# A change to a kernel

A Trainium2 kernel in raw Bass. Each change is traced through the code before it is run; then its result is given, and at the end why.

## The inputs

From the reference program:

~~~python
D_MODEL = 1024
BATCH = 1
SEQ = 256
DEPTH = 2
DEC_BATCH = 8
DEC_SEQ = 8
PAST_LEN = 2048
PAGE_SIZE = 128
N_MEM = 256
D_A = 512
K_A = 31
D_B = 1024
K_B = 4
H_B = 8
BW_B = D_B // H_B
LRU_C = 8.0
D_C = 512
H_C = 4
DH_C = D_C // H_C
N_BRANCH = 3
D_IN = 2 * D_A + 2 * D_B + D_C + N_BRANCH * D_MODEL
SPLITS = (2 * D_A, 2 * D_A + D_B, 2 * D_A + 2 * D_B, 2 * D_A + 2 * D_B + D_C)
D_FF = 2816
N_EXPERTS = 8
TOP_K = 2
D_FF_E = 2816
N_DENSE = (DEPTH + 1) // 2
N_MOE = DEPTH // 2
ALPHA = (2.0 * DEPTH) ** 0.25
BETA = (8.0 * DEPTH) ** -0.25
LN_EPS = 1e-5
kernel_name = 'hybrid_conv_rglru_memxattn_decoder_step'
~~~

The reference program's inputs, by name, type and shape:

~~~text
x_prompt: float32 [1, 256, 1024]
x_sample: float32 [8, 8, 1024]
state_conv_a: float32 [2, 8, 30, 512]
state_conv_b: float32 [2, 8, 3, 1024]
state_rglru: float32 [2, 8, 1024]
cache_mem_k: float32 [2, 8, 256, 4, 128]
cache_mem_v: float32 [2, 8, 256, 4, 128]
mem_prompt: float32 [1, 256, 1024]
w_in: float32 [2, 1024, 6656]
b_in: float32 [2, 6656]
w_conv_a: float32 [2, 31, 512]
b_conv_a: float32 [2, 512]
ln_a_g: float32 [2, 512]
ln_a_b: float32 [2, 512]
w_a_out: float32 [2, 512, 1024]
w_conv_b: float32 [2, 4, 1024]
b_conv_b: float32 [2, 1024]
w_rg_a: float32 [2, 8, 128, 128]
b_rg_a: float32 [2, 1024]
w_rg_x: float32 [2, 8, 128, 128]
b_rg_x: float32 [2, 1024]
lru_lambda: float32 [2, 1024]
w_b_out: float32 [2, 1024, 1024]
w_mem_kv: float32 [2, 1024, 1024]
w_c_out: float32 [2, 512, 1024]
w_mix_out: float32 [2, 1024, 1024]
ln1_g: float32 [2, 1024]
ln1_b: float32 [2, 1024]
w_ff_gate: float32 [1, 1024, 2816]
w_ff_up: float32 [1, 1024, 2816]
w_ff_down: float32 [1, 2816, 1024]
w_router: float32 [1, 1024, 8]
b_router: float32 [1, 8]
w_e_gate: float32 [1, 8, 1024, 2816]
w_e_up: float32 [1, 8, 1024, 2816]
w_e_down: float32 [1, 8, 2816, 1024]
ln2_g: float32 [2, 1024]
ln2_b: float32 [2, 1024]
~~~

## The kernel

This version passes the check below. Parts that the changes do not touch are left out, as marked.

~~~python
from contextlib import ExitStack
import concourse.bass as bass
from concourse import mybir
F32 = mybir.dt.float32
F32R = mybir.dt.float32r
I32 = mybir.dt.int32
U32 = mybir.dt.uint32
ALU = mybir.AluOpType
ACT = mybir.ActivationFunctionType
AX = mybir.AxisListType
P = 128
DEPTH = 2
D = 1024
KT = D // P
SEQ, DEC, DSEQ = 256, 8, 8
# ... lines 16 to 25 left out
D_FF = 2816
FT = D_FF // P
NE = 8
CAP = T // 2
CAP_B = CAP - P
NO_ROW = 4096
# ... lines 32 to 36 left out
SLOTS = 6
# ... lines 38 to 42 left out
BANKS = 8
TURN = (2, 0, 1)
# ... lines 45 to 52 left out
for _name, _n in (("b_in", D_IN // P), ("w_conv_a", JA * K_A), ("b_conv_a", JA), ("ln_a_g", JA), ("ln_a_b", JA),
# ... lines 54 to 56 left out
    _c += _n
NCOL = _c
PAIR = 2 * UNIT
CHUNKS = [[2 * j, 2 * j + 1] for j in range(5)] + [[FT // 2 - 1]]
NJ = len(CHUNKS)
POSITIONS = []
for _j, _pairs in enumerate(CHUNKS):
    POSITIONS += [("gate", _f) for _f in _pairs] + [("up", _f) for _f in _pairs]
    POSITIONS += [("down", _f) for _f in (CHUNKS[_j - 1] if _j else [])]
POSITIONS += [("down", _f) for _f in CHUNKS[-1]]
NPOS = len(POSITIONS)
# ... lines 68 to 74 stand in the diff
XT_TILES = [(BANK_G, 0, 3), (BANK_X, 3, 3), (BANK_U, 6, 2)]
def unit_at(n):
    kind, f = POSITIONS[n]
    return {"gate": 4 * f, "up": 4 * f + 2, "down": 2 * FT + 2 * f}[kind]
def before_in_slot(m):
    q = m - 1
    while SLOT_OF[q % NPOS] != SLOT_OF[m % NPOS]:
        q -= 1
    return q
def fills_of(slot, n=NPOS):
    return sum(s == slot for s in SLOT_OF[:n])
assert len(SLOT_OF) == NPOS
assert all(m - before_in_slot(m) >= SPLIT_AHEAD for m in range(NPOS))
ZA_U, ZA_G, ZB, ZG, ZQ, ZM = 0, JA, 2 * JA, 2 * JA + JB, 2 * JA + 2 * JB, 2 * JA + 2 * JB + JC
class Tile:
    def __init__(self, bank, use):
        self.bank, self.use, self.done = bank, use, None
class Plan:
# ... lines 93 to 117 left out
    def rows(self, l, name, n_units):
# ... lines 119 to 122 left out
        for t in TURN:
            last = t == TURN[-1]
# ... lines 125 to 194 left out
def trunk(nc, x0, x0T, chan, rows, hist, stream, router_w, router_b, experts,
          y, o_a, o_b, o_h, o_k, o_v):
    plan = make_plan()
    n_units = plan.loop_unit
    assert stream.shape[0] == n_units
    with ExitStack() as ctx:
        sbuf_at = [SBUF_FIRST]
        def place(name, shape, at, dt=F32):
            return nc.alloc_sbuf_tensor_at(name, shape, dt, offset=at)
        def sb(name, shape, dt=F32):
# ... lines 205 to 207 left out
            at = sbuf_at[0]
# ... lines 209 to 211 left out
        def sem(name):
            return ctx.enter_context(nc.semaphore(name))
        psum = ctx.enter_context(nc.psum_tensor("psum", [P, BANKS, 512], F32))
# ... lines 215 to 223 left out
        lnp = sb("lnp", [P, 2, D])
# ... lines 225 to 237 left out
        values = sb("values", [P, 3, 2])
        gates = sb("gates", [P, 3, 2])
        rows_in = sb("rows_in", [P, 2], U32)
        rows_next = sb("rows_next", [P, 2], U32)
# ... lines 242 to 250 left out
        def cut(n, a=None):
            at = off[0]
# ... lines 253 to 261 left out
        def share(n, *names):
            at = arena_at + 4 * off[0]
# ... lines 264 to 301 left out
        hTh, hTl = cut_r("hTh", FT * T, FT), cut_r("hTl", FT * T, FT)
# ... lines 303 to 307 left out
        wph = place("wph", [P, E_RING, PAIR], arena_at, F32R)
        wpl = place("wpl", [P, E_RING, PAIR], arena_at + 4 * E_RING * PAIR, F32R)
        outs = arena[:, 0:6 * D].rearrange("p (t r c) -> p t r c", t=3, r=2)
        off[0] = 2 * E_RING * PAIR
# ... lines 312 to 319 left out
        off[0] = 2 * E_RING * PAIR
# ... lines 321 to 323 left out
        lg = cut(3 * NE, 3)
        top = cut(3 * 8, 3)
        topf = cut(3 * 2, 3)
        gate2 = cut(3 * 2, 3)
        den = cut(3)
        m1 = cut(3 * NE, 3)
        m2 = cut(3 * NE, 3)
        hit = cut(3 * NE, 3)
# ... lines 332 to 337 stand in the diff
        xT = place("xT", [P, KT, T], xtl_at)
        e_ring = place("e_ring", [P, E_RING, 2, UNIT], ring_at)
        eps_c = sb("eps_c", [P, 1])
        stats = sb("stats", [P, 3, 2, 6])
        mv = sb("mv", [P, 3, 4])
        lamw = sb("lamw", [P, 6, DEPTH, JB])
        topi = sb("topi", [P, 3, 8], U32)
        slot_full = [sem(f"slot_full{s}") for s in range(SLOTS)]
        e_full = [sem(f"e_full{s}") for s in range(E_RING)]
        hi_e, lo_e, mm_e = sem("hi_e"), sem("lo_e"), sem("mm_e")
        sig_done, gated_done, hid_done = sem("sig_done"), sem("gated_done"), sem("hid_done")
        ht_done, hth_done, htl_done = sem("ht_done"), sem("hth_done"), sem("htl_done")
        xt_done, xeh_done, xel_done = sem("xt_done"), sem("xeh_done"), sem("xel_done")
        idx_mm, idx_done, rows_landed = sem("idx_mm"), sem("idx_done"), sem("rows_landed")
# ... lines 352 to 403 left out
        def filled(eng, *key):
            eng.wait_ge(mm_done, plan.tiles[key].done)
# ... lines 406 to 414 left out
        def weights(eng, *key):
            u = plan.unit_of[key]
            slot_wait(eng, u)
            return ring[:, u % SLOTS, :]
        def slot_wait(eng, u):
            eng.wait_ge(slot_full[u % SLOTS], 16 * (u // SLOTS + 1))
# ... lines 421 to 425 left out
        def make_hi(act, u):
# ... lines 427 to 430 left out
            act.copy(wh[:, q % SPLITS, :], ring[:, u % SLOTS, :]).then_inc(hi_done, 1)
        def make_lo(pool, u):
            q = plan.split[u]
            pool.wait_ge(hi_done, q + 1)
            pool.tensor_tensor(wl[:, q % SPLITS, :], ring[:, u % SLOTS, :], wh[:, q % SPLITS, :].bitcast(F32),
                               ALU.subtract).then_inc(lo_done, 1)
        def near(u, step):
            return (plan.split[u] < sum(done <= step for done in split_steps) + AHEAD and
                    u < sum(done <= step for done in plan.unit_done) + 2 * AHEAD)
        def samp(v):
            return v.rearrange("p (b t) -> p b t", b=DEC)
        def seg_a(j, k, n):
            return ua[:, j, K_A - 1 + SEQ:LEN_A].rearrange("p (b s) -> p b s", b=DEC)[:, :, k:k + n]
        def seg_b(j, k, n):
            return zb[:, j, K_B - 1 + SEQ:LEN_B].rearrange("p (b s) -> p b s", b=DEC)[:, :, k:k + n]
        def col(l, name, n=0, w=1):
# ... lines 447 to 453 stand in the diff
            eng.wait_ge(e_full[r], i * (16 * fills_of(r)) + 16 * (wrap * fills_of(r) + fills_of(r, m % NPOS) + 1))
        def expert_hi(act, m, i=0):
            e_landed(act, m, i)
            if before_in_slot(m) >= 0 or m >= SPLIT_AHEAD:
                act.wait_ge(mm_e, i * NPOS + max(before_in_slot(m) + 1, 1))
            act.copy(wph[:, SLOT_OF[m % NPOS], :], ring_place(m).rearrange("p u c -> p (u c)")).then_inc(hi_e, 1)
        def expert_lo(dve, m, i=0):
            dve.wait_ge(hi_e, i * NPOS + (m + 1))
            s = SLOT_OF[m % NPOS]
            dve.tensor_tensor(wpl[:, s, :], ring_place(m).rearrange("p u c -> p (u c)"), wph[:, s, :].bitcast(F32),
                              ALU.subtract).then_inc(lo_e, 1)
        def used(eng, kind, f, i):
            eng.wait_ge(mm_e, i * NPOS + (AT[kind, f] + 1))
        def turns(eng, turn):
            eng.wait_ge(nv_ready, 1)
            nv = eng.value_load(nvi[0:1, 0:1], min_val=NE, max_val=2 * NE)
            with eng.Fori(0, nv) as i:
# ... lines 471 to 476 left out
        def layer_norm_std(act, n):
            act.wait_ge(eps_ready, 1)
            for m, t in enumerate(TURN):
# ... lines 480 to 484 left out
        def _(sp):
            for u in range(n_units):
                if u - SLOTS in plan.split:
                    sp.wait_ge(lo_done, plan.split[u - SLOTS] + 1)
                elif u - SLOTS in mem_units:
                    sp.wait_ge(meml_ready, mem_units.index(u - SLOTS) + 1)
                elif u >= SLOTS:
                    sp.wait_ge(mm_done, plan.unit_done[u - SLOTS])
                sp.dma_start(ring[:, u % SLOTS, :], stream[u]).then_inc(slot_full[u % SLOTS], 16)
            def load(m, e, i=0):
                first = e * (3 * FT) + unit_at(m % NPOS)
# ... lines 496 to 508 stand in the diff
                    sp.wait_ge(lo_e, i * NPOS + (before_in_slot(m) + 1))
                    load(m, e + 1 if m >= NPOS else e)
            def free_after(i):
                for m in range(NPOS, NPOS + SPLIT_AHEAD):
                    sp.wait_ge(lo_e, i * NPOS + before_in_slot(m) + 1)
                    sp.sem_inc(e_full[SLOT_OF[m % NPOS]], 16)
            with sp.Fori(0, NE - 1) as i:
                expert(i, i, LOAD_AHEAD + NPOS)
            expert(NE - 1, NE - 1, NPOS)
            sp.wait_ge(nv_ready, 1)
            nv = sp.value_load(nvi[0:1, 0:1], min_val=NE, max_val=2 * NE)
            with sp.If(nv > NE):
                for m in range(NPOS, NPOS + LOAD_AHEAD):
                    sp.wait_ge(lo_e, (NE - 1) * NPOS + before_in_slot(m) + 1)
                    load(m, 0)
                with sp.Fori(NE, 2 * NE - 1) as i:
                    expert(i, i - NE, LOAD_AHEAD + NPOS)
                expert(2 * NE - 1, NE - 1, NPOS)
                free_after(2 * NE - 1)
            with sp.Else():
                free_after(NE - 1)
            sp.wait_ge(lo_e, nv * NPOS + SPLIT_AHEAD)
            sp.wait_ge(mm_e, nv * NPOS)
            sp.wait_ge(out_moved, nv * 32 + 48)
            for t in TURN:
                for r in range(2):
                    sp.dma_start(outs[:, t, r, :], out_rows[T * r + TOK[t]:T * r + TOK[t] + P])\
                      .then_inc(out_landed[t], 16)
        @block.gpsimd
        def _(pool):
# ... lines 539 to 556 left out
            for l in range(DEPTH):
# ... lines 558 to 581 left out
                pool.dma_start(lnp[:], rows[l, 0:2].partition_broadcast(P)).then_inc(ln_in, 16)
# ... lines 583 to 619 left out
                if l < DEPTH - 1:
                    pool.dma_start(lnp[:], rows[l, 2:4].partition_broadcast(P)).then_inc(ln_in, 16)
# ... lines 622 to 624 left out
            def fetch(i):
                pool.wait_ge(idx_done, i + 1)
# ... lines 627 to 648 left out
            pool.dma_start(lnp[:], rows[DEPTH - 1, 2:4].partition_broadcast(P)).then_inc(ln_in, 16)
# ... lines 650 to 658 left out
        def _(act):
# ... lines 660 to 667 left out
            for k in range(KT):
                act.copy(xTh[:, k], cb[:, k]).then_inc(xth_ready, 1)
# ... lines 670 to 678 left out
            for l in range(DEPTH):
# ... lines 680 to 736 left out
                for n in range(H_C):
                    made(l, "o", n)
                    act.copy(oTh[:, n], bank(l, "o", n)[:, 0:T]).then_inc(oh_ready, 1)
# ... lines 740 to 748 left out
                for n in range(JA):
                    act.wait_ge(lna_done, JA * l + n + 1)
                    act.copy(sah[:, n], sa[:, n]).then_inc(sah_ready, 1)
# ... lines 752 to 778 left out
                for n in range(JB):
                    act.wait_ge(hg_ready, JB * l + n + 1)
                    act.copy(hgh[:, n], gg[:, n]).then_inc(hgh_ready, 1)
                for n in range(KT):
                    gates_of(1, n, "ya")
                for n in range(KT):
                    split_for(tile_of(l, "yb", n).done)
                    act.wait_ge(mg_ready, KT * l + n + 1)
                    act.copy(mgh[:, n], mg[:, n]).then_inc(mgh_ready, 1)
                split_for(tile_of(l, "mix", 0).done)
                layer_norm_std(act, 2 * l)
                if l % 2 == 0:
                    split_for(tile_of(l, "xt", 0).done)
                    for k in range(KT):
                        emptied(act, l, "xt", k)
                        act.copy(xTh[:, k], xaff[:, k % 3]).then_inc(xth_ready, 1)
                    for f in range(FT):
# ... lines 796 to 800 left out
                        if f:
                            split_for(tile_of(l, "u", f - 1).done)
                            emptied(act, l, "u", f - 1)
                            act.copy(hTh[:, f - 1], dh[:, (f - 1) % 2]).then_inc(dhh_ready, 1)
                    split_for(tile_of(l, "u", FT - 1).done)
                    emptied(act, l, "u", FT - 1)
                    act.copy(hTh[:, FT - 1], dh[:, (FT - 1) % 2]).then_inc(dhh_ready, 1)
                    split_for(tile_of(l, "down", 0).done)
                    layer_norm_std(act, 2 * l + 1)
                    for k in range(KT):
                        emptied(act, l, "xt2", k)
                        act.copy(xTh[:, k], xaff[:, k % 3]).then_inc(xth_ready, 1)
# ... lines 813 to 818 left out
            frees(act.copy(lgT[0:NE], bank("router")[0:NE, 0:T]), "router")
# ... lines 820 to 824 left out
            def rows_hi(i, n):
                b, k, nk = XT_TILES[n]
                act.wait_ge(xt_done, i * 3 + (n + 1))
                act.copy(xe[:, k:k + nk, HI], psum[:, b, 0:nk * CAP].rearrange("p (k c) -> p k c", k=nk))\
                   .then_inc(xeh_done, 1)
            for n in range(3):
                rows_hi(0, n)
            def turn(i, big):
                def gate_chunk(j):
                    w = 2 * P * len(CHUNKS[j])
                    used(act, "gate", CHUNKS[j][-1], i)
                    if j == 0:
                        act.wait_ge(out_moved, i * 32 + 48)
                    if big:
                        act.copy(gate_b[0:CAP_B, 0:w], psum[CAP_B:2 * CAP_B, BANK_X, 0:w])
                    act.activation(sg_e[:, 0:w], psum[:, BANK_G, 0:w], ACT.Sigmoid).then_inc(sig_done, 1)
                def up_chunk(j):
                    if big:
                        w = 2 * P * len(CHUNKS[j])
                        act.wait_ge(gated_done, i * NJ + (j + 1))
                        act.activation(sg_b[0:CAP_B, 0:w], gate_b[0:CAP_B, 0:w], ACT.Sigmoid)
                        used(act, "up", CHUNKS[j][-1], i)
                        act.copy(h_b[0:CAP_B, 0:w], psum[CAP_B:2 * CAP_B, BANK_X, 0:w])
                def hidden_hi(j):
# ... lines 849 to 876 stand in the diff
                    for c in range(2):
                        act.copy(ys_b[0:CAP_B, 512 * c:512 * c + 512], psum[CAP_B:2 * CAP_B, BANK_DB + c, :])
                for c in range(2):
                    act.copy(ys_a[:, 512 * c:512 * c + 512], psum[:, BANK_D + c, :]).then_inc(ys_done, 1)
            turns(act, turn)
            for m, t in enumerate(TURN):
                act.wait_ge(out_landed[t], 32)
                act.activation(outs[:, t, 0, :], outs[:, t, 0, :], ACT.Copy, scale=gates[:, t, 0:1])\
# ... lines 885 to 887 left out
        def _(dve):
# ... lines 889 to 893 left out
            def mac(out, in0, scalar, in1):
                return dve.scalar_tensor_tensor(out=out, in0=in0, scalar=scalar, in1=in1, op0=ALU.mult, op1=ALU.add)
            def over(v, n):
                return v.unsqueeze(1).to_broadcast([P, n, v.shape[-1]])
            def normalise(n, v):
# ... lines 899 to 901 left out
                for m, t in enumerate(TURN):
                    dve.wait_ge(bn_done, 6 * n + 2 * m + 2)
                    dve.bn_aggr(mv[:, t, 0:2], stats[:, t]).then_inc(var_ready, 1)
                for m, t in enumerate(TURN):
                    dve.wait_ge(std_ready, 3 * n + m + 1)
                    link(dve.reciprocal(mv[:, t, 2:3], mv[:, t, 2:3]))
                    dve.tensor_scalar(v[:, t, :], v[:, t, :], mv[:, t, 0:1], mv[:, t, 2:3],
                                      ALU.subtract, ALU.mult).then_inc(xn_ready, 1)
            def gain_bias(n, v):
                dve.wait_ge(xn_ready, 3 * (n + 1))
                dve.wait_ge(ln_in, 16 * (n + 1))
                for t in range(4):
                    if t < 3:
                        dve.tensor_tensor(v[:, t, :], v[:, t, :], lnp[:, 0, :], ALU.mult).then_inc(xg_ready, 1)
# ... lines 916 to 920 left out
            def turned_lo(l, name, ln, first):
                def low(k):
                    dve.wait_ge(xth_ready, first + k + 1)
                    dve.tensor_tensor(xTl[:, k], xaff[:, k % 3], xTh[:, k].bitcast(F32), ALU.subtract)\
                       .then_inc(xtl_ready, 1)
                for k in range(KT):
                    filled(dve, l, name, k)
                    if k >= 3:
                        dve.wait_ge(xtl_ready, first + k - 2)
# ... lines 930 to 944 left out
            def hidden_lo(f):
                dve.wait_ge(dhh_ready, f + 1)
                dve.tensor_tensor(hTl[:, f], dh[:, f % 2], hTh[:, f].bitcast(F32), ALU.subtract)\
                   .then_inc(dhl_ready, 1)
            for k in range(KT):
                dve.wait_ge(xth_ready, k + 1)
                dve.tensor_tensor(xTl[:, k], cb[:, k], xTh[:, k].bitcast(F32), ALU.subtract).then_inc(xtl_ready, 1)
# ... lines 952 to 971 left out
            for l in range(DEPTH):
# ... lines 973 to 989 left out
                for j in range(JA):
                    if j == 3:
                        for n, u in enumerate(mem_units[2 * l:2 * l + 2]):
                            dve.wait_ge(memh_ready, 2 * l + n + 1)
                            dve.tensor_tensor(meml[:, 4 * n:4 * n + 4].rearrange("p a b -> p (a b)"),
                                              ring[:, u % SLOTS, :],
                                              memh[:, 4 * n:4 * n + 4].rearrange("p a b -> p (a b)").bitcast(F32),
                                              ALU.subtract).then_inc(meml_ready, 1)
# ... lines 998 to 1001 left out
                    dve.scalar_tensor_tensor(out=ua[:, j, K_A - 1:K_A - 1 + SEQ], in0=z[:, 0:SEQ], scalar=b,
                                             in1=sg[:, j, 0:SEQ], op0=ALU.add, op1=ALU.mult).then_inc(glu_done, 1)
# ... lines 1004 to 1052 left out
                for j in range(JA):
                    dve.tensor_scalar(sa[:, j], ca[:, j], col(l, "ln_a_g", j), col(l, "ln_a_b", j),
                                      ALU.mult, ALU.add).then_inc(sa_lin, 1)
# ... lines 1056 to 1068 left out
                def add_gated(br, yk, n, done):
# ... lines 1070 to 1073 left out
                    dve.tensor_tensor(mg[:, n], mg[:, n], part[:, n % 2], ALU.add).then_inc(done, 1)
# ... lines 1075 to 1087 left out
                first = slice(SEQ, T, DSEQ)
# ... lines 1089 to 1092 left out
                dve.tensor_tensor_scan(cb.rearrange("p a b -> p (a b)"), aa.rearrange("p a b -> p (a b)"),
                                       ig_flat, 0.0, ALU.mult, ALU.add).then_inc(h_ready, 1)
# ... lines 1095 to 1121 left out
                if l % 2 == 0:
                    turned_lo(l, "xt", "ln1", KT)
                    gain_bias(2 * l, x)
                    for f in range(FT):
# ... lines 1126 to 1135 left out
                        if f:
                            hidden_lo(f - 1)
                    hidden_lo(FT - 1)
                    residual(l, "down")
                    normalise(2 * l + 1, x)
                    turned_lo(l, "xt2", "ln2", 2 * KT)
                    gain_bias(2 * l + 1, x)
            for k in range(KT):
                filled(dve, DEPTH - 1, "xt", k)
            gain_bias(2 * DEPTH - 2, x)
            for m in range(2):
                expert_lo(dve, m)
# ... lines 1148 to 1153 stand in the diff
            dve.wait_ge(const_ready, 6)
            dve.wait_ge(router_in, 32)
            filled(dve, "logits")
            for t in range(3):
                ins = dve.tensor_tensor(lg[:, t, :], bank("logits")[:, NE * t:NE * t + NE], brow, ALU.add)
            frees(ins, "logits")
            emptied(dve, "logits")
            for t in range(3):
                ins = dve.max(top[:, t, :], lg[:, t, :])
# ... lines 1163 to 1167 left out
            dve.tensor_tensor(gate2[:, :, 0:1], top[:, :, 1:2], top[:, :, 0:1], ALU.subtract).then_inc(top_ready, 1)
# ... lines 1169 to 1172 left out
            link(dve.tensor_tensor(hit[:], m1[:], m2[:], ALU.add))
            dve.memset(hit[0:DUP, 2, :], 0.0).then_inc(hit_ready, 1)
            dve.wait_ge(exp_ready, 1)
            link(dve.tensor_scalar(den[:], gate2[:, :, 1], 1.0, None, ALU.add))
# ... lines 1177 to 1179 left out
            for r in range(2):
                link(dve.tensor_scalar(rank[:, :, NE * r:NE * r + NE], m2[:], float(T), -float(NO_ROW),
                                       ALU.mult, ALU.add))
            for t in range(3):
                ins = dve.tensor_scalar(rank[:, t, 0:2 * NE], rank[:, t, 0:2 * NE], token[:, t:t + 1], None, ALU.add)
            link(ins)
            filled(dve, "pos")
            for t in range(3):
                dve.tensor_scalar(m1[:, t, :], bank("pos")[:, NE * t:NE * t + NE], 1.0, None, ALU.add)\
# ... lines 1189 to 1194 left out
            for r in range(2):
                link(dve.tensor_scalar(size[:, NE * r:NE * r + NE], count[:], float(P + CAP * r), None, ALU.is_gt))
            link(dve.tensor_scalar(nmax[:, 1:2], nmax[:, 0:1], float(CAP), float(NE), ALU.is_gt, ALU.mult))
            dve.tensor_scalar(nvi[:], nmax[:, 1:2], float(NE), None, ALU.add).then_inc(nv_ready, 1)
            for t in range(3):
                ins = dve.tensor_tensor(m1[:, t, :], m1[:, t, :], hit[:, t, :], ALU.mult)
            link(ins)
            for t in range(3):
                dve.tensor_scalar(slot[:, t, 0:NE], m1[:, t, :], -1.0, None, ALU.add)
                ins = dve.tensor_scalar(slot[:, t, NE:2 * NE], m1[:, t, :], -1.0 - CAP, None, ALU.add)
            link(ins)
            def choose(i):
                dve.tensor_copy(values[:, :, 0:1], token[:].unsqueeze(2))
                dve.tensor_copy(values[:, :, 1:2], rank[:, :, bass.ds(i, 1)])
# ... lines 1209 to 1220 stand in the diff
                dve.wait_ge(xeh_done, i * 3 + (n + 1))
                turned = psum[:, b, 0:nk * CAP].rearrange("p (k c) -> p k c", k=nk)
                dve.tensor_tensor(xe[:, k:k + nk, LO_B], turned[:, :, P:CAP], xe[:, k:k + nk, HI_B].bitcast(F32),
                                  ALU.subtract)
# ... lines 1225 to 1231 stand in the diff
                rows_lo(0, n)
            def turn(i, big):
                def gate_chunk(j):
                    w = 2 * P * len(CHUNKS[j])
                    dve.wait_ge(sig_done, i * NJ + (j + 1))
                    if big:
                        dve.tensor_tensor(gate_b[0:CAP_B, 0:w], psum[0:CAP_B, BANK_X, 0:w], gate_b[0:CAP_B, 0:w],
                                          ALU.add)
                    dve.tensor_tensor(sg_e[:, 0:w], psum[:, BANK_G, 0:w], sg_e[:, 0:w], ALU.mult)\
                       .then_inc(gated_done, 1)
                def up_chunk(j, m):
                    w = 2 * P * len(CHUNKS[j])
                    used(dve, "up", CHUNKS[j][-1], i)
                    dve.wait_ge(gated_done, i * NJ + (j + 1))
                    if big:
                        dve.wait_ge(hi_e, i * NPOS + (m + 1))
                        dve.tensor_tensor(gate_b[0:CAP_B, 0:w], gate_b[0:CAP_B, 0:w], sg_b[0:CAP_B, 0:w], ALU.mult)
                        dve.tensor_tensor(h_b[0:CAP_B, 0:w], psum[0:CAP_B, BANK_X, 0:w], h_b[0:CAP_B, 0:w], ALU.add)
                        expert_lo(dve, m, i)
                        dve.wait_ge(lo_e, i * NPOS + (m + 1))
                        dve.tensor_tensor(h_b[0:CAP_B, 0:w], h_b[0:CAP_B, 0:w], gate_b[0:CAP_B, 0:w], ALU.mult)
                    dve.tensor_tensor(h_e[:, 0:w], psum[:, BANK_U, 0:w], sg_e[:, 0:w], ALU.mult)\
                       .then_inc(hid_done, 1)
                def hidden_lo(j):
# ... lines 1256 to 1294 stand in the diff
                    for c in range(2):
                        dve.tensor_tensor(ys_b[0:CAP_B, 512 * c:512 * c + 512], psum[0:CAP_B, BANK_DB + c, :],
                                          ys_b[0:CAP_B, 512 * c:512 * c + 512], ALU.add)
                dve.memset(turn_end[:], 0.0).then_inc(turn_done, 1)
            turns(dve, turn)
            for m, t in enumerate(TURN):
                dve.wait_ge(out_scaled, m + 1)
                dve.scalar_tensor_tensor(out=x[:, t, :], in0=x[:, t, :], scalar=ALPHA, in1=outs[:, t, 0, :],
                                         op0=ALU.mult, op1=ALU.add).then_inc(out_first, 1)
# ... lines 1304 to 1310 left out
        def _(pe):
            def product(out, lhs, rhs, k, n, **kw):
                return pe.matmul(out, lhs, rhs, start=(k == 0), stop=(k == n - 1), **kw)
            def step(ins):
                ins.then_inc(mm_done, 1)
            def blocks(key, hi, lo, width, kt=KT, unit=None, turned=None):
                h, low = (v.rearrange("p (k n) -> p k n", n=P) for v in (unit or parts(pe, *key)))
                take(pe, *key)
                for k in range(kt):
# ... lines 1320 to 1322 left out
                    pe.matmul(out, h[:, k], hi[:, k], start=(k == 0), stop=False)
                    pe.matmul(out, h[:, k], lo[:, k], start=False, stop=False)
                    ins = pe.matmul(out, low[:, k], hi[:, k], start=False, stop=(k == kt - 1))
                step(ins)
            def rows_of(key, k, nk, hi, lo, tiles=6):
                h, low = parts(pe, *key)
# ... lines 1329 to 1331 left out
                for t in TURN:
                    r0 = TOK[t]
                    for c in range(2):
                        out, cs = bank(key[0], key[1], 2 * t + c), slice(512 * c, 512 * c + 512)
# ... lines 1336 to 1351 left out
            for l in range(DEPTH):
# ... lines 1353 to 1359 left out
                for c in range(4):
                    h, low = parts(pe, l, "v", c)
                    for m in range(2):
                        if c == 0:
                            take(pe, l, "v", m)
                        for k in (2 * c, 2 * c + 1):
                            out, cs = bank(l, "v", m), slice(512 * (k % 2), 512 * (k % 2) + 512)
# ... lines 1367 to 1422 left out
                for br, yk in BRANCHES:
# ... lines 1424 to 1443 left out
                    hi, lo = (oTh, oTl) if br == 2 else (sah, sal)
                    for n in range(KT):
                        if n % 2 == 0:
                            h, low = parts(pe, l, yk, n // 2)
# ... lines 1448 to 1462 left out
                if l % 2 == 0:
                    for f in range(0, FT, 2):
# ... lines 1465 to 1467 left out
                    for f in range(FT):
                        pe.wait_ge(dhl_ready, f + 1)
                        rows_of((l, "down", f), f, FT, hTh[:, f], hTl[:, f])
# ... lines 1471 to 1473 left out
            for k in range(KT):
                emptied(pe, DEPTH - 1, "xt", k)
                ins = product(bank("router")[0:NE, 0:T], wr[:, k], xT[:, k], k, KT)
# ... lines 1477 to 1479 left out
            for t, r0 in enumerate(TOK):
                ins = pe.transpose(bank("logits")[:, NE * t:NE * t + NE], lgT[0:NE, r0:r0 + P], ident[0:NE, 0:NE])
            step(ins)
            take(pe, "pos")
            pe.wait_ge(hit_ready, 1)
            for t in range(3):
                for s in range(t + 1):
                    product(bank("pos")[:, NE * t:NE * t + NE], (upper if s == t else ones)[:], hit[:, s], s, t + 1)
# ... lines 1488 to 1499 stand in the diff
                pe.wait_ge(rows_landed, i * 32 + 32)
                for k in range(k0, k0 + nk):
                    c = CAP * (k - k0)
                    pe.transpose(psum[:, b, c:c + P], rows_a[:, P * k:P * k + P], ident[:])
# ... lines 1504 to 1564 stand in the diff
                        for n in range(nf):
# ... lines 1566 to 1608 stand in the diff
    k, n = w.shape
    return w.reshape(k // P, P, n // P, P).transpose(2, 1, 0, 3).reshape(n // P, P, k)
def _halves(w):
    return w.reshape(4, P, 4, 2, P).transpose(2, 1, 3, 0, 4).reshape(4, P, UNIT)
def _ffn(gate, up, down):
    import numpy as np
    g, u = (_blocks(a).reshape(FT // 2, 2, P, UNIT) for a in (gate, up))
    return np.concatenate([np.concatenate([g, u], 1).reshape(2 * FT, P, UNIT), down.reshape(FT, P, UNIT)])
def _mix_units(a, l):
# ... lines 1618 to 1626 left out
    both = lambda x, y: np.stack([x, y], 1).reshape(-1, P, UNIT)
    gate = [win[ZM + KT * br:ZM + KT * br + KT] for br in range(3)]
    return np.concatenate([
        za, mem, win[ZQ:ZQ + JC], _blocks(kv[:, :D_C]), v, both(win[ZB:ZB + JB], ck), win[ZG:ZG + JB],
        both(cv, gate[2]), _halves(a["w_c_out"][l]), *rg, gate[0], _halves(a["w_a_out"][l]), gate[1],
# ... lines 1632 to 1672 left out
~~~

## The check

Each version is built for the chip and then run in the instruction-level simulator with its race detector on. The run must end, and the outputs must be finite and agree with the reference within bounds. A version can fail by a data race, a semaphore race, a deadlock, NaN or inf, wrong values, a read of memory that it has not written, or a refusal by the build. The simulator fills memory that was never written with NaN and refuses most reads of bytes that still belong to an earlier tile.

## Change 1, to the kernel above

~~~diff
--- before.py
+++ after.py
@@ -68,7 +68,9 @@
 HI_A, HI_B, LO_B, LO_A = slice(0, P), slice(P, CAP), slice(CAP, CAP + CAP_B), slice(CAP + CAP_B, 2 * CAP)
 BOTH_B, HI = slice(P, CAP + CAP_B), slice(0, CAP)
 AT = {_key: _n for _n, _key in enumerate(POSITIONS)}
-SLOT_OF = [0, 1, 2, 3, 4, 5, 0, 1, 2, 3, 4, 0, 1, 2, 3, 4, 5, 0, 1, 2, 4, 5, 0, 1, 2, 3, 4, 5, 0, 2, 3, 4, 5]
+MID = 3 * len(CHUNKS[0])
+SLOT_OF = [1, 2, 3, 4] + (NJ - 2) * [0, 1, 2, 3, 4, 5] + [1, 2, 3, 0, 5]
+RING_ROW = {_s: _n for _n, _s in enumerate(dict.fromkeys(SLOT_OF))}
 E_RING = 6
 SPLIT_AHEAD, LOAD_AHEAD = 5, 10
 BANK_G, BANK_U, BANK_T, BANK_X, BANK_D, BANK_DB = 0, 1, 2, 3, 4, 6
@@ -332,6 +334,7 @@
         count = cut(NE)
         nmax = cut(2)
         rows_b = lnp[:, 0, :]
+        zero = lnp[0:32, 1, 3 * CAP:3 * CAP + 512]
         pick = lnp[:, 1, 0:3 * CAP].rearrange("p (t c) -> p t c", t=3)
         xe = place("xe", [P, KT, 2 * CAP], xth_at, F32R)
         hT = place("hT", [P, 2, 4, 2 * CAP], xtl_at, F32R)
@@ -447,7 +450,7 @@
             c = COL[name] + n
             return par[:, l, c:c + w]
         def ring_place(m):
-            r = SLOT_OF[m % NPOS]
+            r = RING_ROW[SLOT_OF[m % NPOS]]
             return e_ring[:, (n_units + 2 * r) % SLOTS // 2 if r < SLOTS // 2 else r]
         def e_landed(eng, m, i=0):
             r, wrap = SLOT_OF[m % NPOS], m // NPOS
@@ -496,13 +499,14 @@
                 sp.dma_start(ring_place(m), experts[bass.ds(first, 2)].rearrange("u p c -> p u c"))\
                   .then_inc(e_full[SLOT_OF[m % NPOS]], 16)
             for m in range(LOAD_AHEAD):
-                if m < SLOTS // 2:
-                    for u in (n_units - SLOTS + 2 * m, n_units - SLOTS + 2 * m + 1):
+                r = RING_ROW[SLOT_OF[m]]
+                if SLOT_OF[m] in SLOT_OF[:m]:
+                    sp.wait_ge(lo_e, before_in_slot(m) + 1)
+                elif r < SLOTS // 2:
+                    for u in (n_units - SLOTS + 2 * r, n_units - SLOTS + 2 * r + 1):
                         sp.wait_ge(lo_done, plan.split[u] + 1)
-                elif m < E_RING:
+                else:
                     sp.wait_ge(mm_done, split_steps[-1])
-                else:
-                    sp.wait_ge(lo_e, before_in_slot(m) + 1)
                 load(m, 0)
             def expert(i, e, last):
                 for m in range(LOAD_AHEAD, last):
@@ -849,28 +853,31 @@
                     nf = 2 * len(CHUNKS[j])
                     act.wait_ge(ht_done, i * NJ + (j + 1))
                     if big:
-                        act.copy(hT[:, j % 2, 0:nf, HI_B],
+                        act.copy(hT[:, j // (NJ - 1), 0:nf, HI_B],
                                  psum[:, BANK_U, 0:nf * CAP_B].rearrange("p (f c) -> p f c", f=nf))
-                    act.copy(hT[:, j % 2, 0:nf, HI_A], psum[:, BANK_T, 0:nf * P].rearrange("p (f c) -> p f c", f=nf))\
+                    act.copy(hT[:, j // (NJ - 1), 0:nf, HI_A], psum[:, BANK_T, 0:nf * P].rearrange("p (f c) -> p f c", f=nf))\
                        .then_inc(hth_done, 1)
                 for n, (kind, f) in enumerate(POSITIONS):
                     j = f // 2
                     ends = f == CHUNKS[j][-1]
                     if kind == "up" and ends:
                         up_chunk(j)
+                    if not big and kind == "gate" and j == NJ - 1:
+                        hidden_hi(j - 1)
                     expert_hi(act, n + SPLIT_AHEAD, i)
+                    if not big and kind == "gate" and not ends and j:
+                        hidden_hi(j - 1)
                     if kind == "gate" and ends:
                         gate_chunk(j)
-                    if n == AT["up", 1]:
+                    if big and n == AT["up", 1]:
                         hidden_hi(0)
-                    if kind == "down" and ends and j + 1 < NJ - 1:
+                    if big and kind == "down" and ends and j + 1 < NJ - 1:
                         hidden_hi(j + 1)
-                    if n == AT["up", FT // 2 - 1]:
-                        for k in range(2):
-                            rows_hi(i + 1, k)
                     if n == AT["down", CHUNKS[NJ - 2][0]]:
+                        rows_hi(i + 1, 0)
                         hidden_hi(NJ - 1)
                     if n == AT["down", CHUNKS[NJ - 2][-1]]:
+                        rows_hi(i + 1, 1)
                         rows_hi(i + 1, 2)
                 used(act, "down", FT // 2 - 1, i)
                 if big:
@@ -1148,6 +1155,7 @@
             dve.memset(slot[:], -1.0).then_inc(lg_zero, 1)
             dve.memset(rank[:], 0.0)
             dve.memset(ys_b, 0.0)
+            dve.memset(zero, 0.0)
             dve.memset(rows_in[:], 0)
             dve.memset(rows_next[:], 0)
             dve.wait_ge(lg_zero, 1)
@@ -1209,12 +1217,12 @@
                 for t in range(3):
                     dve.tensor_scalar(pick[:, t, :], iota[:], slot[:, t, bass.ds(i, 1)], None,
                                       ALU.is_equal).then_inc(pick_ready, 1)
-            def rows_chosen(i):
+            def rows_chosen(i, chosen):
                 dve.wait_ge(idx_mm, i + 1)
-                dve.tensor_copy(rows_in[:, 0:1], psum[:, BANK_T, 0:1])
-                dve.tensor_copy(rows_in[0:CAP_B, 1:2], psum[0:CAP_B, BANK_T, 2:3])
-                dve.tensor_scalar(rows_next[:, 0:1], psum[:, BANK_T, 1:2], float(NO_ROW), None, ALU.add)
-                dve.tensor_scalar(rows_next[0:CAP_B, 1:2], psum[0:CAP_B, BANK_T, 3:4], float(NO_ROW), None,
+                dve.tensor_copy(rows_in[:, 0:1], chosen[:, 0:1])
+                dve.tensor_copy(rows_in[0:CAP_B, 1:2], chosen[0:CAP_B, 2:3])
+                dve.tensor_scalar(rows_next[:, 0:1], chosen[:, 1:2], float(NO_ROW), None, ALU.add)
+                dve.tensor_scalar(rows_next[0:CAP_B, 1:2], chosen[0:CAP_B, 3:4], float(NO_ROW), None,
                                   ALU.add).then_inc(idx_done, 1)
             def rows_lo(i, n):
                 b, k, nk = XT_TILES[n]
@@ -1225,7 +1233,7 @@
                 dve.tensor_tensor(xe[:, k:k + nk, LO_A], turned[:, :, 0:P], xe[:, k:k + nk, HI_A].bitcast(F32),
                                   ALU.subtract).then_inc(xel_done, 1)
             choose(0)
-            rows_chosen(0)
+            rows_chosen(0, psum[:, BANK_T, 0:4])
             for m in range(2, SPLIT_AHEAD):
                 expert_lo(dve, m)
             for n in range(3):
@@ -1256,39 +1264,42 @@
                     nf = 2 * len(CHUNKS[j])
                     dve.wait_ge(hth_done, i * NJ + (j + 1))
                     if big:
-                        dve.tensor_tensor(hT[:, j % 2, 0:nf, LO_B],
+                        dve.tensor_tensor(hT[:, j // (NJ - 1), 0:nf, LO_B],
                                           psum[:, BANK_U, 0:nf * CAP_B].rearrange("p (f c) -> p f c", f=nf),
-                                          hT[:, j % 2, 0:nf, HI_B].bitcast(F32), ALU.subtract)
-                    dve.tensor_tensor(hT[:, j % 2, 0:nf, LO_A],
+                                          hT[:, j // (NJ - 1), 0:nf, HI_B].bitcast(F32), ALU.subtract)
+                    dve.tensor_tensor(hT[:, j // (NJ - 1), 0:nf, LO_A],
                                       psum[:, BANK_T, 0:nf * P].rearrange("p (f c) -> p f c", f=nf),
-                                      hT[:, j % 2, 0:nf, HI_A].bitcast(F32), ALU.subtract).then_inc(htl_done, 1)
+                                      hT[:, j // (NJ - 1), 0:nf, HI_A].bitcast(F32), ALU.subtract).then_inc(htl_done, 1)
                 for n, (kind, f) in enumerate(POSITIONS):
                     j = f // 2
                     ends = f == CHUNKS[j][-1]
+                    if not big and kind == "gate" and j == NJ - 1:
+                        hidden_lo(j - 1)
                     if not (big and kind == "up" and ends):
                         expert_lo(dve, n + SPLIT_AHEAD, i)
+                    if n == 0:
+                        dve.wait_ge(idx_done, i + 1)
+                        choose(i + 1)
+                    if not big and kind == "gate" and not ends and j:
+                        hidden_lo(j - 1)
                     if kind == "gate" and ends:
                         gate_chunk(j)
                     if kind == "up" and ends:
                         up_chunk(j, n + SPLIT_AHEAD)
-                    if n == AT["up", 1]:
+                    if big and n == AT["up", 1]:
                         hidden_lo(0)
-                    if kind == "down" and ends and j + 1 < NJ - 1:
+                    if big and kind == "down" and ends and j + 1 < NJ - 1:
                         hidden_lo(j + 1)
-                    if n == AT["gate", 4] + 2:
+                    if n == AT["gate", 3]:
                         dve.wait_ge(out_moved, i * 32 + 48)
-                        dve.wait_ge(idx_done, i + 1)
                         dve.tensor_copy(rows_out[:], rows_next[:]).then_inc(scur_done, 1)
                         dve.wait_ge(scur_done, i + 1)
-                        choose(i + 1)
-                    if n == AT["gate", 7]:
-                        rows_chosen(i + 1)
-                    if n == AT["up", FT // 2 - 1]:
-                        for k in range(2):
-                            rows_lo(i + 1, k)
+                        rows_chosen(i + 1, psum[:, BANK_U, 2 * P:2 * P + 4] if big else psum[:, BANK_X, 0:4])
                     if n == AT["down", CHUNKS[NJ - 2][0]]:
+                        rows_lo(i + 1, 0)
                         hidden_lo(NJ - 1)
                     if n == AT["down", CHUNKS[NJ - 2][-1]]:
+                        rows_lo(i + 1, 1)
                         rows_lo(i + 1, 2)
                 if big:
                     dve.wait_ge(ys_done, i * 2 + 2)
@@ -1488,12 +1499,12 @@
             for s in range(3):
                 ins = product(bank("pos")[:, 3 * NE:4 * NE], ones[:], hit[:, s], s, 3)
             step(ins)
-            def choose(i):
+            def choose(i, chosen):
                 pe.wait_ge(pick_ready, i * 3 + 3)
                 for t in range(3):
-                    product(psum[:, BANK_T, 0:2], pick[:, t, 0:P], values[:, t, :], t, 3)
+                    product(chosen[:, 0:2], pick[:, t, 0:P], values[:, t, :], t, 3)
                 for t in range(3):
-                    ins = product(psum[0:CAP_B, BANK_T, 2:4], pick[:, t, P:CAP], values[:, t, :], t, 3)
+                    ins = product(chosen[0:CAP_B, 2:4], pick[:, t, P:CAP], values[:, t, :], t, 3)
                 ins.then_inc(idx_mm, 1)
             def rows_turned(i, n):
                 b, k0, nk = XT_TILES[n]
@@ -1504,61 +1515,66 @@
                     ins = pe.transpose(psum[:, b, c + P:c + CAP], rows_b[0:CAP_B, P * k:P * k + P],
                                        ident[0:CAP_B, 0:CAP_B])
                 ins.then_inc(xt_done, 1)
-            choose(0)
+            choose(0, psum[:, BANK_T, 0:4])
             for n in range(3):
                 rows_turned(0, n)
             def turn(i, big):
-                def split_of(kind, f):
-                    n = AT[kind, f]
-                    pe.wait_ge(lo_e, i * NPOS + (n + 1))
-                    return [v[:, SLOT_OF[n], :].rearrange("p (u c) -> p u c", u=2) for v in (wph, wpl)]
+                def split_of(kind, f, n, at):
+                    m = AT[kind, f]
+                    pe.wait_ge(lo_e, at + (m + n))
+                    s = SLOT_OF[m]
+                    return [v[:, s:s + n].rearrange("p s (u c) -> p (s u) c", u=2) for v in (wph, wpl)]
                 def triple(out, hi, lo, h, low, first, final):
-                    pe.matmul(out, hi, h, start=first, stop=False)
-                    pe.matmul(out, lo, h, start=False, stop=False)
-                    return pe.matmul(out, hi, low, start=False, stop=final)
+                    pe.matmul(out, hi, h, start=first, stop=False, skip_group_check=True)
+                    pe.matmul(out, lo, h, start=False, stop=False, skip_group_check=True)
+                    return pe.matmul(out, hi, low, start=False, stop=final, skip_group_check=True)
                 def packed(bank_b, cs, both, hi, h, low, first, final):
                     pe.matmul(psum[0:2 * CAP_B, bank_b, cs], both, h, start=first, stop=final, skip_group_check=True)
                     return pe.matmul(psum[0:CAP_B, bank_b, cs], hi, low, start=False, stop=final,
                                      skip_group_check=True)
-                def into(kind, j, b):
-                    for n, f in enumerate(CHUNKS[j]):
-                        h, low = split_of(kind, f)
-                        cs = slice(2 * P * n, 2 * P * n + 2 * P)
-                        for k in range(KT):
-                            ks = slice(P * k, P * k + P)
-                            if n == 0 and j == 0 and k in (0, 3, 6):
-                                pe.wait_ge(xel_done, i * 3 + (k // 3 + 1))
-                            ins = triple(psum[:, b, cs], xe[:, k, HI_A], xe[:, k, LO_A], h[:, :, ks], low[:, :, ks],
-                                         k == 0, k == KT - 1)
-                        if not big:
-                            ins.then_inc(mm_e, 1)
-                def into_b(kind, j):
-                    for n, f in enumerate(CHUNKS[j]):
-                        h, low = split_of(kind, f)
-                        cs = slice(2 * P * n, 2 * P * n + 2 * P)
-                        for k in range(KT):
-                            ks = slice(P * k, P * k + P)
-                            ins = packed(BANK_X, cs, xe[:, k, BOTH_B], xe[:, k, HI_B], h[:, :, ks], low[:, :, ks],
-                                         k == 0, k == KT - 1)
-                        ins.then_inc(mm_e, 1)
-                def down(f):
-                    h, low = split_of("down", f)
-                    j = f // 2
+                def into(kind, j, b, at, halfway=None):
+                    n = len(CHUNKS[j])
+                    h, low = split_of(kind, CHUNKS[j][0], n, at)
+                    for k in range(KT):
+                        ks = slice(P * k, P * k + P)
+                        if kind == "gate" and j == 0 and k in (0, 3, 6):
+                            pe.wait_ge(xel_done, i * 3 + (k // 3 + 1))
+                        ins = triple(psum[:, b, 0:2 * P * n], xe[:, k, HI_A], xe[:, k, LO_A], h[:, :, ks],
+                                     low[:, :, ks], k == 0, k == KT - 1)
+                        if k == 4 and halfway:
+                            halfway()
+                    if not big:
+                        ins.then_inc(mm_e, n)
+                def into_b(kind, j, at):
+                    n = len(CHUNKS[j])
+                    h, low = split_of(kind, CHUNKS[j][0], n, at)
+                    for k in range(KT):
+                        ks = slice(P * k, P * k + P)
+                        ins = packed(BANK_X, slice(0, 2 * P * n), xe[:, k, BOTH_B], xe[:, k, HI_B], h[:, :, ks],
+                                     low[:, :, ks], k == 0, k == KT - 1)
+                    ins.then_inc(mm_e, n)
+                def clear_down():
+                    for c in range(2):
+                        pe.matmul(psum[:, BANK_D + c, :], zero[:, 0:P], zero, start=True, stop=False,
+                                  skip_group_check=True)
+                        if big:
+                            pe.matmul(psum[0:2 * CAP_B, BANK_DB + c, :], zero[:, 0:2 * CAP_B], zero, start=True,
+                                      stop=False, skip_group_check=True)
+                def down(f, at, hidden):
+                    h, low = split_of("down", f, 1, at)
                     for u in range(2):
-                        m = 2 * (f % 2) + u
-                        first, final = f == 0 and u == 0, f == FT // 2 - 1 and u == 1
-                        th = hT[:, j % 2, m]
+                        th = hidden[:, 2 * (f % 2) + u]
+                        final = f == FT // 2 - 1 and u == 1
                         for c in range(2):
                             cs = slice(512 * c, 512 * c + 512)
                             ins = triple(psum[:, BANK_D + c, :], th[:, HI_A], th[:, LO_A], h[:, u, cs], low[:, u, cs],
-                                         first, final)
+                                         False, final)
                             if big:
                                 ins = packed(BANK_DB + c, slice(0, 512), th[:, BOTH_B], th[:, HI_B], h[:, u, cs],
-                                             low[:, u, cs], first, final)
+                                             low[:, u, cs], False, final)
                     ins.then_inc(mm_e, 1)
-                def turn_hidden(j):
-                    nf = 2 * len(CHUNKS[j])
-                    pe.wait_ge(hid_done, i * NJ + (j + 1))
+                def turn_hidden(nf, at):
+                    pe.wait_ge(hid_done, at)
                     for n in range(nf):
                         ins = pe.transpose(psum[:, BANK_T, P * n:P * n + P], h_e[:, P * n:P * n + P], ident[:])
                     if big:
@@ -1566,43 +1582,65 @@
                             ins = pe.transpose(psum[:, BANK_U, CAP_B * n:CAP_B * n + CAP_B],
                                                h_b[0:CAP_B, P * n:P * n + P], ident[0:CAP_B, 0:CAP_B])
                     ins.then_inc(ht_done, 1)
-                for j in range(NJ):
-                    if j:
-                        pe.wait_ge(gated_done, i * NJ + j)
-                    into("gate", j, BANK_G)
+                begin = i * NPOS
+                into("gate", 0, BANK_G, begin)
+                if big:
+                    into_b("gate", 0, begin)
+                into("up", 0, BANK_U, begin)
+                pe.wait_ge(gated_done, i * NJ + 1)
+                if big:
+                    into_b("up", 0, begin)
+                    clear_down()
+                    pe.wait_ge(hid_done, i * NJ + 1)
+                    choose(i + 1, psum[:, BANK_U, 2 * P:2 * P + 4])
+                    turn_hidden(4, i * NJ + 1)
+                else:
+                    clear_down()
+                    choose(i + 1, psum[:, BANK_X, 0:4])
+                with pe.Fori(0, NJ - 2) as j:
+                    at, done = i * NPOS + j * MID, i * NJ + j
+                    pe.wait_ge(gated_done, done + 1)
                     if big:
-                        if j:
-                            pe.wait_ge(hid_done, i * NJ + j)
-                        into_b("gate", j)
-                    if j == 3:
-                        pe.wait_ge(htl_done, i * NJ + j)
-                        choose(i + 1)
-                    if j:
-                        pe.wait_ge(htl_done, i * NJ + j)
-                    into("up", j, BANK_U)
+                        into("gate", 1, BANK_G, at)
+                        into_b("gate", 1, at)
+                        pe.wait_ge(idx_done, i + 2)
+                        pe.wait_ge(htl_done, done + 1)
+                        into("up", 1, BANK_U, at)
+                        pe.wait_ge(gated_done, done + 2)
+                        into_b("up", 1, at)
+                    else:
+                        into("gate", 1, BANK_G, at, lambda: turn_hidden(4, done + 1))
+                        into("up", 1, BANK_U, at)
+                        pe.wait_ge(htl_done, done + 1)
+                    for f in CHUNKS[0]:
+                        down(f, at, hT[:, 0])
                     if big:
-                        pe.wait_ge(gated_done, i * NJ + (j + 1))
-                        into_b("up", j)
-                    if j == 3:
-                        pe.wait_ge(idx_done, i + 2)
-                    if j == NJ - 1:
-                        pe.wait_ge(gated_done, i * NJ + NJ)
-                        rows_turned(i + 1, 0)
-                        if big:
-                            pe.wait_ge(hid_done, i * NJ + NJ)
-                        rows_turned(i + 1, 1)
-                    for n, f in enumerate(CHUNKS[j - 1] if j else []):
-                        if n == 0:
-                            pe.wait_ge(htl_done, i * NJ + j)
-                        if n == 1 and j == NJ - 1:
-                            turn_hidden(j)
-                        down(f)
-                    if j < NJ - 1:
-                        turn_hidden(j)
-                pe.wait_ge(htl_done, i * NJ + NJ)
+                        turn_hidden(4, done + 2)
+                last = i * NJ + (NJ - 1)
+                pe.wait_ge(gated_done, last)
+                if big:
+                    into("gate", NJ - 1, BANK_G, begin)
+                    into_b("gate", NJ - 1, begin)
+                    pe.wait_ge(htl_done, last)
+                    into("up", NJ - 1, BANK_U, begin)
+                    pe.wait_ge(gated_done, last + 1)
+                    into_b("up", NJ - 1, begin)
+                else:
+                    into("gate", NJ - 1, BANK_G, begin, lambda: turn_hidden(4, last))
+                    into("up", NJ - 1, BANK_U, begin)
+                    pe.wait_ge(htl_done, last)
+                down(FT // 2 - 3, begin, hT[:, 0])
+                pe.wait_ge(gated_done, last + 1)
+                rows_turned(i + 1, 0)
+                turn_hidden(2, last + 1)
+                down(FT // 2 - 2, begin, hT[:, 0])
+                rows_turned(i + 1, 1)
+                if big:
+                    pe.wait_ge(htl_done, last + 1)
                 rows_turned(i + 1, 2)
-                for f in CHUNKS[NJ - 1]:
-                    down(f)
+                if not big:
+                    pe.wait_ge(htl_done, last + 1)
+                down(FT // 2 - 1, begin, hT[:, 1])
             turns(pe, turn)
     return nc
 def _blocks(w):
~~~

### Trace

1. Hunks in order.
 - SLOT_OF is rewritten; MID=6 and RING_ROW are new.
 - `zero` is a new view of lnp.
 - `ring_place` goes through RING_ROW, and the first SP loads follow it.
 - ACT: hT index becomes `j // (NJ - 1)`; hidden_hi and rows_hi move.
 - DVE: memset of zero; rows_chosen takes a PSUM view (inside a turn BANK_X or BANK_U instead of BANK_T); choose, rows_chosen, hidden_lo and rows_lo move.
 - PE: paired matmuls with `then_inc(mm_e, n)`, clear_down on BANK_D/BANK_DB, an inner Fori over chunks 1..4, transposes inside a gate group.

2. Positions: chunk 0 is 0..3, chunks 1..4 are 4..27, then gate10=28, up10=29, down8=30, down9=31, down10=32. SLOT_OF has 4+24+5=33 entries. Reuse distances: m=0,1,2 wrap from 28,29,30, distance 5; m=3 from 26, 10; m=4 from 31, 6; m=5..8 from 0..3, 5; m=9 from 32, 10; middle 6; m=28,29,30 from 23,24,25, 5; m=31 from 22, 9; m=32 from 27, 5. The assert holds.

3. Do pairs sit side by side in wph? Chunk 0 gate takes slots 1,2 and up 3,4. Middle gate takes 0,1, up 2,3, down 4,5. `v[:, s:s + n]` is then [P,2,2048], rearranged to [P,4,UNIT]; `h[:, :, ks]` is 4x128=512 columns into `psum[:, b, 0:512]`, one bank. Chunk 5 gives 256. The wait `at + (m + n)` for middle gate is at+6, both splits present. Trip j=3: at=i*33+18, waits for 24; gates 8,9 are 22,23. Correct.

4. First loads. RING_ROW is {1:0,2:1,3:2,4:3,0:4,5:5}. m=0..2 wait for the trunk units of rows 0..2; m=3,4 for `split_steps[-1]`; m=5..8 wait lo_e 1..4; m=9 is the first use of row 5 and waits mm_done. Does SP block something it feeds? lo_e 1..4 need only loads 0..3, and turn 0 reaches hi(9) at n=4. No cycle. e_full stays indexed by slot, with fills 5,6,6,6,5,5. free_after's m=33..37 use slots 1,2,3,4,0, one increment each.

5. Can mm_e rising by two strand ACT? hi(5) needs 1, hi(6) 2: the pair gives 2, and gates 0,1 need lo_e 2, ready beforehand. hi(7), hi(8) need 3,4 after up. hi(10), hi(11) need 5,6, after the pair 4,5, whose splits were made at n=0. hi(33) needs 29 from gate10. The Trainium skill speaks of compute increments by 1, but names no failure for an engine increment of 2; some risk for the build remains.

6. Small turn, first trip. PE: gate 0, up 0, gated_done 1, clear_down, choose. Pick comes from DVE at n=0, after lo(5), which needs only mm_e>=1. In the Fori, gate 1 runs to k=4, then turn_hidden waits hid_done 1, given by DVE at n=3 after lo(8). ACT at n=4 does hi(9), then hidden_hi(0); DVE does the same with hidden_lo(0). hi(10), needing gate 1 complete, comes after. No cycle. At n=28 the order is reversed: hidden_hi(4) before hi(33), because hi(33) needs mm_e i*33+29, and hidden_lo(4) likewise precedes lo(33).

7. hT[:,0] now serves chunks 0..4 alone. Is it overwritten under down? PE issues down for chunk j before turn_hidden of j+1, and the Trainium skill's TensorE page has matmuls complete in program order, so ht_done implies those reads ended. HI is rewritten only after PE passed `htl_done`. Chunk 5 goes to hT[:,1], so down(9) may run beside hidden_hi(5). down(10) waits htl_done last+1 in both branches.

8. h_e, sg_e and BANK_U in the small turn: sg_e is rewritten by gate_chunk(1) after mm_e counts gate 1, which follows the halfway wait on hid_done 1; the reader up_chunk(0) is over. up 1 enters BANK_U after the same wait. BANK_G is guarded by gated_done, BANK_T by the previous htl_done.

9. Big turn. After `hid_done` 1, choose writes BANK_U columns 256..259, and turn_hidden writes 0..127 (4x32). ACT hidden_hi(0) reads U at n=3; DVE hidden_lo(0) waits hth_done; rows_chosen reads U at n=5, later on DVE. Could ACT and DVE collide in the bank? ACT's next U read is hidden_hi(1), behind PE's turn_hidden of chunk 1, behind `pe.wait_ge(idx_done, i + 2)`. That wait also protects the columns from up 1. DVE reaches rows_chosen through lo(10) and gate_chunk(1), both needing only gate 1. BANK_X: gate into_b follows hid_done from turn_hidden; up into_b follows gated_done. BANK_T and U are rewritten at the loop's end after htl_done done+1 and hid_done done+2.

10. Small choose writes BANK_X columns 0..3. Its previous contents, rows_turned tile 1, were released by xel_done i*3+2, waited in gate 0. The next writer, rows_turned(i+1,1), comes after rows_landed, which follows idx_done.

11. clear_down. Operands are zero[0:32,0:128] and zero[0:32,0:512], fp32, into BANK_D; 64 columns into DB's partitions 0..63. start=True clears the bits, writes zeros and sets them, so every down with first=False adds. Earlier ys reads of D and DB precede gated_done i*NJ+1 on ACT and DVE. Every product in down now passes False as first, with final on down(10).

12. Who writes and overwrites zero? It is columns 480..991 of lnp row 1; pick ends at 480 and rows_b is row 0. The DVE memset follows gain_bias on the same engine and precedes pick_ready, which PE waits on in choose(0). The last reload of lnp must already follow PE's reads of pick and rows_b; clear_down stands before choose in both branches. The pool's wait is left out.

13. choose(i+1) at DVE n=0 rewrites pick and values behind `dve.wait_ge(idx_done, i + 1)`, itself after idx_mm i+1, so PE's reads ended. rows_in is rewritten at n=5; rows_landed for turn i preceded xel. rows_next is copied to rows_out after out_moved, and scur_done is waited before the overwrite.

14. Turn's end. rows_turned 0 waits gated_done last+1 for G; tile 1 follows turn_hidden's hid_done for X; tile 2 in U waits htl_done when big. ACT order rows_hi 0, hidden 5, rows_hi 1, 2 matches PE, and DVE the same. xe is rewritten only after all gate and up products.

15. The early splits of m=0,1 now land in wph/wpl slots 1,2 rather than 0,1; the arena's trunk tenants there and ACT's waits are left out, so this cannot be decided from the lines.

16. No fault emerges. The riskiest access is rows_chosen's read of BANK_U in a big turn, closed by PE's `idx_done, i + 2`; the residue is the arena aliasing and the increment by 2. The forecast is a pass.

Verdict before the run: it passes the check (chance of passing: 80 in 100).

### Result

The version passed the check. It also gave the right result on a Trainium2 chip.

## Why change 1 passed

A near version failed with a data race:

~~~text
PsumBankConflict: PSUM bank conflict (core 0): Activation READ(psum) and the earlier PE WRITE(psum) both use PSUM bank 1, partitions 0-31, and nothing orders them: the earlier instruction is PE instruction #5813 and engine Activation is only synchronized with PE instructions through #5810.
Prior Instruction I-13577 :  PE Matmult out=[dt.float32@psum_set+768:[[4096, 128], [1, 2]]] in=[dt.float32@values_69_set+4:[[6, 128], [1, 2]], dt.float32@lnp_55_set+1344:[[2048, 128], [1, 128]]] start_tensor_calc=False stop_tensor_calc=True tile_size=(128, 128) tile_position=(0, 0) 
[cut]
~~~

From that version to this one:

~~~diff
--- before.py
+++ after.py
@@ -1592,6 +1592,7 @@
                     into_b("up", 0, begin)
                     clear_down()
+                    pe.wait_ge(hid_done, i * NJ + 1)
+                    choose(i + 1, psum[:, BANK_U, 2 * P:2 * P + 4])
                     turn_hidden(4, i * NJ + 1)
-                    choose(i + 1, psum[:, BANK_U, 2 * P:2 * P + 4])
                 else:
                     clear_down()
~~~

In a big turn the four chosen-row columns now lie in BANK_U at `2 * P:2 * P + 4`, the bank into which `turn_hidden` also transposes and which ACT reads in `hidden_hi(0)`. ACT's only wait there is `act.wait_ge(ht_done, i * NJ + (j + 1))`, raised by the last transpose of `turn_hidden`. This version issues `choose(i + 1, psum[:, BANK_U, 2 * P:2 * P + 4])` before `turn_hidden(4, i * NJ + 1)`. The Trainium skill's TensorE page has matmuls complete in program order, so ht_done also covers choose's writes.

The near version issued choose after `turn_hidden`. The message shows this: the prior PE Matmult writes `psum_set+768`, which is 512 + 256, bank 1 column 256, from values and lnp (pick), and ACT is synchronized only through #5810 while the write is #5813. The columns are disjoint from the transposes', but the PSUM page makes the conflict one of bank and quadrant, reads against writes included.

The added `pe.wait_ge(hid_done, i * NJ + 1)` stands before choose because DVE's `up_chunk` reads BANK_U until hid_done. DVE's read of the columns in `rows_chosen` waits for `idx_mm` and comes after `hidden_lo(0)`, so the transposes of `turn_hidden`, which write the bank after choose, are over by then. The next writer of the bank after them, the `up` product of chunk 1, waits for `pe.wait_ge(idx_done, i + 2)`.

The trace in hindsight. Step 9 decided it, but partly: it took up the U bank, hid_done, the later reads and `idx_done, i + 2`, yet asked only about ACT against DVE and never stated that choose precedes the transposes whose ht_done frees ACT. Step 16 calls `idx_done, i + 2` the closing line; that guards the later overwrite and `hidden_hi(1)`, not `hidden_hi(0)`. Step 3's "four" of `[P,4,UNIT]` with UNIT columns recounts correctly. Step 11's "ys reads of D and DB precede gated_done i*NJ+1 on ACT and DVE" holds, though gated_done is incremented by DVE alone, ACT's part reaching it through sig_done. False in a detail: step 5's "the pair 4,5, whose splits were made at n=0"; only split 5 is made at n=0, and split 4 is made before the turn begins, which leaves the conclusion unchanged. Steps 4, 12 and 15 rested on left-out lines. The pass settles, for the simulator and this chip run, the doubts over increments of 2 and the arena.

To carry over. When a PE write is added to a PSUM bank that another engine reads, find the semaphore that releases that reader and check that the new write is issued before the matmul or transpose that raises it, or else behind a PE wait that shows the read is over (as `hid_done` does here for DVE's `up_chunk`), even if the columns are disjoint.
